# A change to a kernel

A Trainium2 kernel in raw Bass. Each change is traced through the code before it is run; then its result is given, and at the end why.

## The inputs

From the reference program:

~~~python
D_MODEL = 1024
BATCH = 1
SEQ = 256
DEPTH = 1
DEC_BATCH = 1
DEC_SEQ = 64
PAST_LEN = 256
CHUNK = 64
EPS = 1e-6
GDN_HEADS = 4
GDN_DK = 128
GDN_DV = 128
CONV_W = 4
GDN_QK = GDN_HEADS * GDN_DK
GDN_VW = GDN_HEADS * GDN_DV
CONV_DIM = 2 * GDN_QK + GDN_VW
MLA_HEADS = 4
Q_RANK = 384
KV_RANK = 256
NOPE_DIM = 128
ROPE_DIM = 64
V_DIM = 128
QK_DIM = NOPE_DIM + ROPE_DIM
ROPE_THETA = 10000.0
Q_BLOCK = 128
MIX_WIDTH = GDN_VW + MLA_HEADS * V_DIM
IN_WIDTH = CONV_DIM + GDN_VW + 2 * GDN_HEADS + Q_RANK + KV_RANK + ROPE_DIM
N_MEM = 256
MEM_HEADS = 4
MEM_HEAD_DIM = 128
N_EXPERTS = 32
TOP_K = 4
D_FF = D_MODEL
SWIGLU_ALPHA = 1.702
SWIGLU_LIMIT = 7.0
MOE_BLOCK = 128
kernel_name = 'hybrid_gdn_mla_memxattn_moe_stream_step'
F32 = jnp.float32
~~~

The reference program's inputs, by name, type and shape:

~~~text
x_prompt: float32 [1, 256, 1024]
x_sample: float32 [1, 64, 1024]
cache_kv_latent: float32 [1, 1, 256, 256]
cache_k_rope: float32 [1, 1, 256, 64]
state_gdn: float32 [1, 1, 4, 128, 128]
state_conv: float32 [1, 1, 3, 1536]
cache_mem_k: float32 [1, 1, 256, 4, 128]
cache_mem_v: float32 [1, 1, 256, 4, 128]
mem_prompt: float32 [1, 256, 1024]
norm_mix: float32 [1, 1024]
w_in: float32 [1, 1024, 2760]
conv_w: float32 [1, 4, 1536]
a_log: float32 [1, 4]
dt_bias: float32 [1, 4]
gdn_norm: float32 [1, 128]
q_a_norm: float32 [1, 384]
w_qb: float32 [1, 384, 768]
kv_a_norm: float32 [1, 256]
w_kvb: float32 [1, 256, 1024]
q_norm: float32 [1, 192]
k_nope_norm: float32 [1, 128]
k_rope_norm: float32 [1, 64]
w_out: float32 [1, 1024, 1024]
norm_mem: float32 [1, 1024]
mem_norm: float32 [1, 1024]
w_mq: float32 [1, 1024, 512]
w_mk: float32 [1, 1024, 512]
w_mv: float32 [1, 1024, 512]
mq_norm: float32 [1, 128]
mk_norm: float32 [1, 128]
w_mo: float32 [1, 512, 1024]
norm_ffn: float32 [1, 1024]
w_router: float32 [1, 1024, 32]
b_router: float32 [1, 32]
w_gu: float32 [1, 32, 1024, 2048]
b_gu: float32 [1, 32, 2048]
w_down: float32 [1, 32, 1024, 1024]
b_down: float32 [1, 32, 1024]
~~~

## The kernel

This version passes the check below. Parts that the changes do not touch are left out, as marked.

~~~python
from contextlib import ExitStack
import numpy as np
import concourse.bass as bass
from concourse import mybir
F32 = mybir.dt.float32
BF16 = mybir.dt.bfloat16
I32 = mybir.dt.int32
ALU = mybir.AluOpType
ACT = mybir.ActivationFunctionType
AX = mybir.AxisListType.X
P = 128
D = 1024
KD = D // P
SEQ, DEC, PAST = 256, 64, 256
T = SEQ + DEC
TB = (T + P - 1) // P
CH = 64
NC = T // CH
CONV_DIM, CW = 1536, 4
NU, NZ = CONV_DIM // P, 4
H, HD = 4, 128
Q_RANK, KV_RANK, ROPE = 384, 256, 64
QK = HD + ROPE
# ... lines 24 to 26 left out
CLW = Q_RANK + KV_RANK + ROPE
NKEY = SEQ + PAST + DEC
# ... lines 29 to 41 left out
def constants():
# ... lines 43 to 53 left out
    half = ROPE // 2
# ... lines 55 to 66 left out
def trunk_kernel(nc, x_prompt, x_sample, cache_kv_latent, cache_k_rope, state_gdn, state_conv, cache_mem_k,
# ... lines 68 to 72 left out
    with ctx:
# ... lines 74 to 76 left out
        def sem(name):
            if name not in sems:
                sems[name] = ctx.enter_context(nc.semaphore(name))
            return sems[name]
        ONCE = {
            "tensor": ["ab_tr", "gcum_mm", "gbc_mm", "sum_mm", "lg_mm", "rank_mm", "cnt_mm", "gt_tr", "start_mm",
# ... lines 83 to 90 stand in the diff
            return sem(next(engine for engine in ONCE if name in ONCE[engine]) + "_events")
        def at(name):
            engine = next(engine for engine in ONCE if name in ONCE[engine])
            return sem(engine + "_events"), ONCE[engine].index(name) + 1
# ... lines 95 to 97 left out
        W = sb("weights", 24576)
        V = sb("stream", 8192)
        R = sb("small_weights", 4352)
        X = sb("x", TB * D)
        XS = sb("scaled", TB * D)
        HM = sb("hT", KD * T)
        KV = sb("mem_kv", 4096)
        CO = sb("const", C_N)
        GN = sb("gain_rows", 768)
        GC = sb("gain_cols", 64)
        SM = sb("stats", 480)
        PS = [ctx.enter_context(nc.psum_tensor(f"bank{i}", [P, 512], F32)) for i in range(8)]
# ... lines 110 to 114 left out
        cos = CO[:, C_COS:C_COS + 96].rearrange("p (b f) -> p b f", b=TB)
        sin = CO[:, C_SIN:C_SIN + 96].rearrange("p (b f) -> p b f", b=TB)
        minus_half = CO[:, C_MH:C_MH + 1]
        amask = CO[:, C_AM:C_AM + P]
        g_kva, g_q, g_kr, g_mk = GN[:, 0:256], GN[:, 256:448], GN[:, 448:512], GN[:, 512:640]
# ... lines 120 to 122 left out
        c_qa, c_kn, c_gdn, c_mq = GC[:, 32:35], GC[:, 35:36], GC[:, 36:37], GC[:, 37:38]
# ... lines 124 to 132 left out
        cl = V[:, 5192:5192 + TB * CLW].rearrange("p (b n) -> p b n", b=TB)
# ... lines 134 to 156 left out
        ktok = W[0:CH, 5120:7680].rearrange("p (c n) -> p c n", c=NC)
# ... lines 158 to 167 left out
        cqT = W[:, 15360:16320].rearrange("p (k t) -> p k t", k=3)
        latT = HM[:, 1280:2432].rearrange("p (k t) -> p k t", k=2)
        kT = W[:, 16384:18688].rearrange("p (h t) -> p h t", h=H)
        vk = W[:, 18688:21248].rearrange("p (b n) -> p b n", b=5)
        qTn = W[:, 21248:22528].rearrange("p (h t) -> p h t", h=H)
        qTr = W[0:ROPE, 22528:23808].rearrange("p (h t) -> p h t", h=H)
        kpeT = W[0:ROPE, 23808:24384]
        gstate = X[:, 0:1024].rearrange("p (s n) -> p s n", s=2)
        qraw = X[:, 1024:1792]
        lat_past = X[:, 1792:2304].rearrange("p (b n) -> p b n", b=2)
        kpe_past = X[:, 2304:2432].rearrange("p (b n) -> p b n", b=2)
        otok = X[0:CH, 2432:2944]
        vnew = XS[0:CH, 2560:3072]
        gb = SM[0:CH, 160:200].rearrange("p (c n) -> p c n", c=NC)
        gts = SM[0:CH, 200:220]
        beta = SM[0:CH, 220:240]
# ... lines 184 to 187 left out
        t20b = SM[0:CH, 320:340]
        eal = SM[0:CH, 340:344]
        st = SM[:, 344:364]
        ssq = SM[:, 364:376]
        eglast = SM[:, 380:400]
# ... lines 193 to 203 stand in the diff
        cs_out = XS[0:3, :].rearrange("p (s n) -> p s n", s=2)
        wmq_sb = W[:, 16384:20480].rearrange("p (k n) -> p k n", k=KD)
        wmo_sb = W[:, 20480:24576].rearrange("p (k n) -> p k n", k=4)
        gu_sb = W[:, 0:16384].rearrange("p (k n) -> p k n", k=KD)
        dn_sb = W[:, 16384:24576].rearrange("p (k n) -> p k n", k=KD)
# ... lines 209 to 247 left out
        def bcast(ap, shape, *axes):
            for a in axes:
                ap = ap.unsqueeze(a)
# ... lines 251 to 257 stand in the diff
            for b in range(TB):
                rows = P if b < 2 else DEC
                qs = slice(b * P, b * P + rows)
                ks = slice(0, (b + 1) * P) if b < 2 else slice(SEQ, NKEY)
                vs = [vk[:, i, h * P:(h + 1) * P] for i in range(b + 1)] if b < 2 else \
                    [vk[:, 2, h * P:(h + 1) * P], vk[:, 3, h * P:(h + 1) * P], vk[0:DEC, 4, h * P:(h + 1) * P]]
                mla_units.append((rows, [(qTn[:, h, qs], kT[:, h, ks]), (qTr[:, h, qs], kpeT[:, ks])],
                                  ks.stop - ks.start, b < 2, vs, hT[:, H + h, qs]))
# ... lines 266 to 271 stand in the diff
        def _(sp):
            def load(dst, src, name):
                sp.dma_start(dst, src).then_inc(sem(name), 16)
            def k_major(w, k0, k1):
                return w[k0 * P:k1 * P, :].rearrange("(k p) n -> p k n", p=P)
            def b_major(a):
# ... lines 278 to 283 stand in the diff
            load(x3[:, 0:2, :], b_major(x_prompt[0]), "ld_x")
            load(x3[0:DEC, 2, :], x_sample[0], "ld_x")
            for n in range(2):
                load(w_in_sb[:, 4 * n:4 * n + 4, :], k_major(w_in[0], 4 * n, 4 * n + 4), f"ld_win{n}")
            load(wqb_sb, k_major(w_qb[0], 0, 3), "ld_wq")
# ... lines 289 to 297 left out
            sp.dma_start(b_major(p_mk[0, 0].rearrange("t h d -> t (h d)")), mk_out).then_inc(sem("st_mk"), 16)
            sp.wait_ge(sem("mv_ready"), 2)
            sp.dma_start(b_major(p_mv[0, 0].rearrange("t h d -> t (h d)")), vm_p).then_inc(sem("st_out"), 16)
            sp.wait_ge(sem("state_new"), 4)
            sp.dma_start(p_s[0, 0].rearrange("h k v -> k h v"), gstate[:, 0, :].rearrange("p (h v) -> p h v", h=H))\
              .then_inc(sem("st_state"), 16)
            sp.wait_ge(sem("state_new"), 5)
            sp.dma_start(s_s[0, 0].rearrange("h k v -> k h v"), gstate[:, 1, :].rearrange("p (h v) -> p h v", h=H))\
              .then_inc(sem("st_state"), 16)
            sp.wait_ge(*at("lat_ready"))
            sp.dma_start(b_major(p_lat[0, 0]), cl[:, 0:2, 384:640]).then_inc(sem("st_lat"), 16)
            sp.dma_start(s_lat[0, 0], cl[0:DEC, 2, 384:640]).then_inc(sem("st_lat"), 16)
            sp.wait_ge(*at("kpe_ready"))
            sp.dma_start(b_major(p_kpe[0, 0]), cl[:, 0:2, 640:704]).then_inc(sem("st_lat"), 16)
            sp.dma_start(s_kpe[0, 0], cl[0:DEC, 2, 640:704]).then_inc(sem("st_lat"), 16)
            sp.wait_ge(sem("gdn_mix"), NC)
            sp.wait_ge(sem("st_lat"), 64)
            sp.wait_ge(sem("cl_tr"), 7)
# ... lines 316 to 361 left out
            for j in range(NC):
                dst = yp[0, j * CH:(j + 1) * CH, :] if j < SEQ // CH else ys[0]
                for half in range(2):
                    sp.dma_start(dst[:, 512 * half:512 * half + 512], yacc[64 * half:64 * half + 64, j, :])\
                      .then_inc(sem("st_out"), 16)
            for name, n in (("st_state", 2), ("st_lat", 4), ("st_conv", 2), ("st_mk", 1), ("st_out", 1 + 2 * NC)):
# ... lines 368 to 374 stand in the diff
                done[0] += 1
                pool.tensor_tensor(tile, tile, minus_half[0:tile.shape[0], :].broadcast_to(list(tile.shape)), ALU.pow).then_inc(sem("root_ready"), 1)
            def head_roots(n, rows, heads):
                for _ in range(n):
                    root(st[0:rows, 0:heads])
            root(st[:, 0:2])
# ... lines 381 to 395 stand in the diff
            def run(out, in_, func=ACT.Copy, **kw):
                return act.activation(out, in_, func, **kw)
            act.dma_start(conv7[0:3, :], state_conv[0, 0]).then_inc(sem("ld_rows"), 16)
            act.dma_start(conv7[3:7, :], conv_w[0]).then_inc(sem("ld_rows"), 16)
            for src, r0, nr in ((norm_mix, 0, 8), (norm_mem, 8, 8), (mem_norm, 16, 8), (norm_ffn, 24, 8),
                                (q_a_norm, 32, 3), (k_nope_norm, 35, 1), (gdn_norm, 36, 1), (mq_norm, 37, 1)):
                act.dma_start(g_rows[r0:r0 + nr, :], src[0].rearrange("(k p) -> k p", p=P)).then_inc(sem("ld_rows"), 16)
            for src, c0, n in ((kv_a_norm, 0, 256), (q_norm, 256, 192), (k_rope_norm, 448, 64), (mk_norm, 512, 128),
                               (b_router, 640, 32), (dt_bias, 672, 4), (a_log, 676, 4)):
                act.dma_start(GN[:, c0:c0 + n], src.broadcast_to([P, n])).then_inc(sem("ld_gn"), 16)
            def squares(src, b, col, junk, tag):
                run(junk, src[:, b, :], ACT.Square, accum_out=ssq[:, col:col + 1]).then_inc(sem(tag), 1)
# ... lines 408 to 450 left out
            for f in range(NU + NZ + 3):
                if f <= NU + NZ:
                    act.wait_ge(sem("u_mm"), f + 1)
                    src = PS[2 + f % 3]
# ... lines 455 to 464 left out
            for n in range(2 * TB):
                b, half = n // 2, n % 2
# ... lines 467 to 469 left out
                run(cl[0:rows, b, c0:c1], PS[n % 2][0:rows, 0:c1 - c0]).then_inc(sem("cl_ev"), 1)
            act.wait_ge(*at("gb_ready"))
            run(beta.rearrange("p (c h) -> p c h", c=NC), gb[:, :, H:2 * H], ACT.Sigmoid).then_inc(mark("beta_ready"), 1)
# ... lines 473 to 475 left out
            run(t20b, t20b, ACT.Exp, scale=-1.0).then_inc(sem("sp_act"), 1)
# ... lines 477 to 479 left out
            run(egc, gcum, ACT.Exp).then_inc(mark("egc_ready"), 1)
# ... lines 481 to 483 left out
            m.then_inc(mark("ebc_ready"), 1)
            act.wait_ge(*at("diff_ready"))
# ... lines 486 to 488 left out
            run(sq8[:, :, 0:SEQ], upad[:, 0:8, 0:SEQ], ACT.Square).then_inc(sem("sq_ready"), 1)
            run(sq8[:, :, SEQ:T], upad[:, 0:8, SEQ + 3:SEQ + 3 + DEC], ACT.Square).then_inc(sem("sq_ready"), 1)
            act.wait_ge(sem("rows_tr"), NORM["x"] + KD)
            for n in range(2 * NC):
                c = n // 2
                act.wait_ge(sem("kv_tr"), n + 1)
                run((vtok if n % 2 else ktok)[:, c, :], PS[3 + n % 4][0:CH, :]).then_inc(sem("kv_ev"), 1)
# ... lines 496 to 499 left out
            act.wait_ge(*at("qg_ready"))
# ... lines 501 to 507 left out
            for c in range(NC):
# ... lines 509 to 553 stand in the diff
                        rows, terms, nkeys, masked, vs, out = units[n]
# ... lines 555 to 557 left out
                        run(prob[0:rows, n % 2, 0:nkeys], PS[n % 2][0:rows, 0:nkeys], ACT.Exp, scale=scale,
# ... lines 559 to 584 left out
            for k in range(KD):
                feature_major(k, (6, 7), "x2n", hT, None, c_mem, T)
            act.wait_ge(sem("rows_tr"), NORM["x2n"] + KD)
# ... lines 588 to 593 stand in the diff
                act.wait_ge(sem("qmT_tr"), b + 1)
                run(qmT[:, :, b * P:b * P + rows], PS[4 + b % 2][:, :].rearrange("p (h t) -> p h t", h=H)[:, :, 0:rows],
                    scale=c_mq).then_inc(sem("qmT_ev"), 1)
            attention("mem", mem_units, HD ** -0.5)
# ... lines 598 to 602 left out
            act.wait_ge(*at("top_ready"))
# ... lines 604 to 607 left out
            run(gateT, PS[3][0:E, 0:384]).then_inc(mark("gt_ev"), 1)
            for b in range(TB):
                run(xparts[:, b, 0, :], xs3[:, b, :]).then_inc(sem("part0"), 1)
            def turn(it):
                act.wait_ge(sem("gt_ready"), it + 1)
                run(sig_sb, gt_sb, ACT.Sigmoid, scale=ALPHA).then_inc(sem("sig_ready"), 1)
# ... lines 614 to 625 left out
        def _(pe):
            def mm(out, lhsT, rhs, start=True, stop=True):
                return pe.matmul(out, lhsT, rhs, start=start, stop=stop)
            def tr(out, in_):
                return pe.transpose(out, in_, ident[0:in_.shape[0], 0:in_.shape[0]])
# ... lines 631 to 638 left out
            pe.wait_ge(sem("ld_rows"), 160)
# ... lines 640 to 683 left out
            for n in range(2 * TB):
                b, half = n // 2, n % 2
# ... lines 686 to 688 left out
                    pe.wait_ge(sem("cl_ev"), n - 1)
# ... lines 690 to 703 left out
            pe.wait_ge(sem("cl_ev"), 2 * TB)
# ... lines 705 to 724 left out
            for n in range(2 * NC):
# ... lines 726 to 728 left out
                for h in range(H):
                    src = qkn[:, H + h, c * CH:(c + 1) * CH] if not isv else \
# ... lines 731 to 769 left out
            pe.wait_ge(*at("kneg_ready"))
            for c in range(NC):
                for h in range(H):
                    i = 4 * c + h
                    m = mm(PS[c // 2][:, 256 * (c % 2) + h * CH:256 * (c % 2) + (h + 1) * CH],
                           kneg[:, c, h * P:(h + 1) * P], TT2[:, i, 1, :])
                m.then_inc(sem("w_mm"), 1)
# ... lines 777 to 783 stand in the diff
                    pe.wait_ge(sem("state_new"), c)
                else:
                    pe.wait_ge(*at("state0"))
                for h in range(H):
                    hs, i = slice(h * P, (h + 1) * P), 4 * c + h
# ... lines 789 to 875 stand in the diff
                        rows, terms, nkeys, masked, vs, out = units[n]
                        if n >= 2:
                            pe.wait_ge(sem("att_ex"), ATT[tag] + n - 1)
                        for t, (q, k) in enumerate(terms):
# ... lines 880 to 891 left out
                    if n >= 2:
# ... lines 893 to 897 left out
                        for t, v in enumerate(vs):
                            kr = v.shape[0]
                            m = mm(PS[4 + u][:, 0:rows], v, probT[0:kr, u, t * P:t * P + rows], t == 0, t == len(vs) - 1)
# ... lines 901 to 906 stand in the diff
                s, q = n // 3, n % 3
# ... lines 908 to 912 left out
            def project(tag, lhs, w, nk, loads, banks):
                for n in range(2 * TB):
                    b, half = n // 2, n % 2
# ... lines 916 to 936 left out
            for b in range(TB):
                rows = P if b < 2 else DEC
                pe.wait_ge(sem("qm_ready"), b + 1)
# ... lines 940 to 973 left out
            for n in range(2 * TB):
                b, half = n // 2, n % 2
# ... lines 976 to 1053 left out
        def _(dve):
            steps = [0]
            def link(ins):
                steps[0] += 1
                ins.then_inc(sem("dve_step"), 1)
                dve.wait_ge(sem("dve_step"), steps[0])
            def tt(out, a, b, op):
                return dve.tensor_tensor(out, a, b, op)
# ... lines 1062 to 1070 left out
            def rstd(dst, sums, n):
                rooted(ts(dst, sums, 1.0 / n, EPS, ALU.mult, ALU.add))
            def head_norm(x, sq, rows, heads, width, gain=None):
                s = st[0:rows, 0:heads]
                link(tt(sq, x, x, ALU.mult))
                link(dve.tensor_reduce(s, sq, AX, ALU.add))
                rstd(s, s, width)
                last = tt(x, x, bcast(s, [rows, heads, width], 2), ALU.mult)
                if gain is not None:
# ... lines 1080 to 1085 stand in the diff
                tt(t[0], x1, c, ALU.mult)
                tt(t[1], x2, s, ALU.mult)
                tt(t[2], x2, c, ALU.mult)
                link(tt(t[3], x1, s, ALU.mult))
                tt(x1, t[0], t[1], ALU.subtract)
                return tt(x2, t[2], t[3], ALU.add)
# ... lines 1092 to 1095 left out
            for b in range(2):
                ts(mem3[:, b, :], mem3[:, b, :], st[:, b:b + 1]).then_inc(sem("mem_scaled"), 1)
# ... lines 1098 to 1114 left out
            dve.tensor_copy(upad[:, :, 3 + SEQ:6 + SEQ], convw[:, :, 0:3]).then_inc(mark("upad_ready"), 1)
            dve.wait_ge(*at("upad_ready"))
            dve.wait_ge(sem("x_scaled"), TB)
            dve.memset(gstate[:, 0, :], 0.0).then_inc(mark("state0"), 1)
# ... lines 1119 to 1151 left out
            for n, w in enumerate((8, 8, 4)):
                src = PS[n][0:CH, 0:CH * w].rearrange("p (n i) -> p n i", i=CH)
# ... lines 1154 to 1156 left out
            ts(decT, decT, 0.0, None, ALU.min).then_inc(mark("diff_ready"), 1)
            dve.tensor_copy(eglast, ebc[:, :, CH - 1])
            dve.wait_ge(sem("dec_exp"), 2)
            tt(decT, decT, bcast(u64, full, 1), ALU.mult).then_inc(mark("dec_ready"), 1)
# ... lines 1161 to 1170 left out
            dve.wait_ge(*at("dec_ready"))
# ... lines 1172 to 1174 left out
            for c in range(NC):
                cs = slice(4 * c, 4 * c + 4)
                dve.wait_ge(sem("kq_mm"), c + 1)
                src = PS[c % 3][0:CH, :].rearrange("p (h a i) -> p h a i", h=H, a=2)
                tt(KQ[:, cs, :], src[:, :, 0, :], decT[:, cs, :], ALU.mult)
                tt(MT[:, cs, :], src[:, :, 1, :], decT[:, cs, :], ALU.mult).then_inc(sem("kq_ev"), 1)
# ... lines 1181 to 1186 left out
            def level_mask(l):
                tt(cmasks[l % 2], MT, bcast(lvl_masks[:, l, :], full, 1), ALU.mult).then_inc(sem("cm_ready"), 1)
            level_mask(1)
            dve.wait_ge(sem("kq_mm"), NC)
            q4 = qkn[:, 0:H, :].rearrange("p h (c i) -> p h c i", c=NC)
            e4 = ebc.rearrange("p (c h) i -> p h c i", c=NC)
# ... lines 1193 to 1203 stand in the diff
                        dve.wait_ge(sem("t0_ev"), NC)
                    elif c == 0:
# ... lines 1206 to 1211 left out
            for c in range(NC):
                k4 = ktok[:, c, :].rearrange("p (h d) -> p h d", h=H)
                m = tt(kneg[:, c, :].rearrange("p (h d) -> p h d", h=H), k4,
                       bcast(egc[:, 4 * c:4 * c + 4], [CH, H, HD], 2), ALU.mult)
            link(m)
            ts(kneg, kneg, -1.0).then_inc(mark("kneg_ready"), 1)
            for c in range(NC):
# ... lines 1219 to 1277 stand in the diff
                        rows, terms, nkeys, masked, vs, out = units[n]
                        dve.wait_ge(sem("att_s"), ATT[tag] + n + 1)
# ... lines 1280 to 1286 left out
                        ts(a, a, -scale).then_inc(sem("att_mx"), 1)
# ... lines 1288 to 1300 left out
            def add_rows(tag, banks):
                for n in range(2 * TB):
                    b, half = n // 2, n % 2
# ... lines 1304 to 1306 left out
                    tt(xx, xx, PS[banks[n % len(banks)]][0:rows, :], ALU.add).then_inc(sem("res_add"), 1)
# ... lines 1308 to 1314 left out
            add_rows("x2", (0, 1, 2, 3))
            scale_rows("x2", 5)
# ... lines 1317 to 1324 stand in the diff
            link(dve.tensor_copy(bhi, braw))
            link(tt(braw, braw, bhi, ALU.subtract))
# ... lines 1327 to 1330 left out
            dve.tensor_copy(b3[64:96, :], braw[64:96, :]).then_inc(mark("b3_ready"), 1)
# ... lines 1332 to 1353 left out
            dve.memset(KV[:, 1206:1207], 0.0).then_inc(mark("mask_ready"), 1)
            dve.memset(KV[:, 1207:1208], 0.0).then_inc(mark("top_ready"), 1)
# ... lines 1356 to 1371 left out
            dve.tensor_reduce(tot, flags, AX, ALU.add).then_inc(mark("tot_ready"), 1)
            for n in range(2 * TB):
                b, half = n // 2, n % 2
# ... lines 1375 to 1406 left out
            def rows_back(it, g):
                dve.wait_ge(sem("slots_tr"), g + 1)
                src = PS[5][:, 0:TB * 64].bitcast(BF16)[:, 0:T].rearrange("p (j t) -> p j t", j=NC)
# ... lines 1410 to 1477 left out
~~~

## The check

Each version is built for the chip and then run in the instruction-level simulator with its race detector on. The run must end, and the outputs must be finite and agree with the reference within bounds. A version can fail by a data race, a semaphore race, a deadlock, NaN or inf, wrong values, a read of memory that it has not written, or a refusal by the build. The simulator fills memory that was never written with NaN and refuses most reads of bytes that still belong to an earlier tile. The race detector takes semaphore waits and drains, with what follows from them, as order. Queue order serves between TensorE's matmuls and transposes, except in the row-tile case below; on another engine it does not order a compute instruction's write after an earlier compute instruction's read, whatever the distance. It also counts as data races, when nothing orders them, two engines on one PSUM bank and 32-partition quadrant, reads included; two matmuls from different row tiles of one tiling mode into one bank and quadrant; and two Pool instructions in which different Q7 cores both read or both write the same 16 partitions, the cores being counted from each operand's start partition. A wait on an engine's compute instruction covers its earlier compute instructions. Most reads of SBUF or PSUM bytes last written under another tensor's name are refused, padding included.

## Change 1, to the kernel above

~~~diff
--- before.py
+++ after.py
@@ -83,8 +83,8 @@
                        "list_mm"],
             "scalar": ["beta_ready", "egc_ready", "ebc_ready", "kpe_ev", "gt_ev"],
             "vector": ["upad_ready", "state0", "gb_ready", "sp_abs", "g_ready", "g2_ready", "gcum_ready",
-                       "diff_ready", "dec_ready", "qg_ready", "kneg_ready", "kd_ready", "cq_ready", "lat_ready",
-                       "kpe_ready", "b3_ready", "mask_ready", "top_ready", "gate_ready", "tot_ready", "hot_ready",
+                       "diff_ready", "dec_ready", "qg_ready", "cq_ready", "lat_ready", "kpe_ready", "kneg_ready",
+                       "kd_ready", "b3_ready", "mask_ready", "top_ready", "gate_ready", "tot_ready", "hot_ready",
                        "list_ready", "y_final"],
         }
         def mark(name):
@@ -193,11 +193,10 @@
         amx = SM[:, 400:402]
         asum = SM[:, 402:404]
         arec = SM[:, 404:406]
+        head_ss = SM[:, 432:480].rearrange("p (n h) -> p n h", h=H)
         qk_ss = SM[:, 408:432]
         prob = R[:, 0:640].rearrange("p (u n) -> p u n", u=2)
         probT = R[:, 640:1024 + 384].rearrange("p (u n) -> p u n", u=2)
-        nrm_tmp = XS[:, 0:1024]
-        qtmp = R[:, 2304:3072]
         om = HM[:, 0:1280].rearrange("p (h t) -> p h t", h=H)
         qmraw = XS[:, 1024:1536]
         qmT = R[:, 1408:2688].rearrange("p (h t) -> p h t", h=H)
@@ -251,7 +250,7 @@
             return ap.broadcast_to(shape)
         def pieces(f):
             return [(upad[:, f, 0:SEQ], 0, SEQ), (upad[:, f, SEQ + 3:SEQ + 3 + DEC], SEQ, DEC)]
-        kraw = X[:, 1024:1536]
+        kraws = [X[:, 1024:1536], W[:, 1792:2304]]
         cmasks = [W[0:CH, 1280 * i:1280 * i + 1280].rearrange("p (n i) -> p n i", n=NP_) for i in range(2)]
         mla_units, mem_units = [], []
         for h in range(H):
@@ -266,6 +265,13 @@
                 km, vm = (km_p, vm_p) if b < 2 else (km_s, vm_s)
                 mem_units.append((rows, [(qmT[:, h, qs], km[:, h, :])], NMEM, False,
                                   [vm[:, i, h * P:(h + 1) * P] for i in range(2)], om[:, h, qs]))
+        MIX = [("a", 0), ("lat", 0), ("b", 0), ("q", 0), ("a", 1), ("out", 0), ("b", 1), ("q_norm", 0), ("q", 1),
+               ("a", 2), ("out", 1), ("b", 2), ("q_norm", 1), ("q", 2), ("a", 3), ("out", 2), ("b", 3),
+               ("q_norm", 2), ("k", 0), ("a", 4), ("out", 3), ("b", 4), ("k", 1), ("k_norm", 0), ("k", 2),
+               ("out", 4), ("k_norm", 1), ("k", 3), ("k_norm", 2), ("k", 4), ("k_norm", 3), ("k_norm", 4)]
+        taken_at = [({"b": "out", "q": "q_norm", "k": "k_norm"}[s], i) for s, i in MIX if s in ("b", "q", "k")]
+        used_at = [m for m in MIX if m[0] in ("out", "q_norm", "k_norm")]
+        HEAD_NORMS = [used_at.index(m) for m in taken_at] + [len(used_at) + b for b in range(TB)]
         ROOTS_QK = 5
         block = ctx.enter_context(nc.Block())
         @block.sync
@@ -278,6 +284,7 @@
                 return a.rearrange("(b p) n -> p b n", p=P)
             load(mem3, b_major(mem_prompt[0]), "ld_mem")
             load(CO[:, :], consts, "ld_const")
+            sp.wait_ge(sem("ld_rows"), 160)
             load(wmk_sb, k_major(w_mk[0], 0, KD), "ld_wmk")
             load(kcache, b_major(cache_mem_k[0, 0].rearrange("t h d -> t (h d)")), "ld_kcache")
             load(wmv_sb, k_major(w_mv[0], 0, KD), "ld_wmv")
@@ -368,7 +375,7 @@
                 sp.wait_ge(sem(name), 16 * n)
         @block.gpsimd
         def _(pool):
-            done = [0]
+            done, taken = [0], 0
             pool.wait_ge(sem("ld_const"), 16)
             def root(tile):
                 pool.wait_ge(sem("var_ready"), done[0] + 1)
@@ -381,15 +388,16 @@
             root(ssq[:, 0:3])
             head_roots(2, P, H)
             root(qk_ss)
-            head_roots(NC, CH, H)
-            head_roots(3, P, TB)
-            for rows in (P, P, DEC):
-                head_roots(1, rows, H)
-            for rows in (P, P, P, P, DEC):
-                head_roots(1, rows, H)
+            for n in range(3):
+                root(st[:, 0:TB])
+            for step, i in [s for s in MIX if s[0] in ("out", "q_norm", "k_norm")]:
+                rows = CH if step == "out" else (DEC if (step, i) in (("q_norm", 2), ("k_norm", 4)) else P)
+                root(head_ss[0:rows, HEAD_NORMS.index(taken) % 12, :])
+                taken += 1
             root(ssq[:, 5:8])
             for rows in (P, P, DEC):
-                head_roots(1, rows, H)
+                root(head_ss[0:rows, HEAD_NORMS.index(taken) % 12, :])
+                taken += 1
             root(ssq[:, 8:11])
         @block.scalar
         def _(act):
@@ -509,45 +517,80 @@
                 act.wait_ge(sem("w_mm"), min(c | 1, NC - 1) + 1)
                 run(wT[:, 4 * c:4 * c + 4, :], PS[c // 2][:, 256 * (c % 2):256 * (c % 2) + 256]
                     .rearrange("p (h i) -> p h i", h=H)).then_inc(sem("w_ev"), 1)
-            for c in range(NC):
+            events = [0]
+            def head_squares(srcs, rows, width, junk):
+                n = events[0]
+                if n:
+                    act.wait_ge(sem("act_step"), n)
+                for h, src in enumerate(srcs):
+                    m = run(junk[0:rows, width * h:width * (h + 1)], src, ACT.Square,
+                            accum_out=head_ss[0:rows, n % 12, h:h + 1])
+                m.then_inc(sem("act_step"), 1)
+                events[0] += 1
+            def scan_b(c):
                 act.wait_ge(sem("o_mm"), c + 1)
+                head_squares([PS[4][0:CH, h * P:(h + 1) * P] for h in range(H)], CH, HD, W[:, 512:1280])
                 if c:
                     act.wait_ge(sem("o_tr"), c)
                 run(otok, PS[4][0:CH, :]).then_inc(sem("o_copy"), 1)
-            for k in range(3):
-                act.wait_ge(sem("cl_tr"), k + 1)
-                run(cqT[:, k, :], PS[k % 2][:, 0:T], scale=c_qa[:, k:k + 1]).then_inc(sem("cq_ev"), 1)
-            for k in range(2):
-                act.wait_ge(sem("cl_tr"), 4 + k)
-                run(latT[:, k, 0:SEQ], PS[0][:, 0:SEQ])
-                run(latT[:, k, SEQ:NKEY], PS[1][:, 0:PAST + DEC]).then_inc(sem("lat_ev"), 1)
-            act.wait_ge(sem("cl_tr"), 7)
-            run(kpeT[:, 0:SEQ], PS[0][0:ROPE, 0:SEQ])
-            run(kpeT[:, SEQ:NKEY], PS[1][0:ROPE, 0:PAST + DEC]).then_inc(mark("kpe_ev"), 1)
-            act.wait_ge(sem("st_mk"), 16)
-            for b in range(TB):
-                rows = P if b < 2 else DEC
-                act.wait_ge(sem("q_mmla"), b + 1)
+            def latents():
+                for k in range(3):
+                    act.wait_ge(sem("cl_tr"), k + 1)
+                    run(cqT[:, k, :], PS[k % 2][:, 0:T], scale=c_qa[:, k:k + 1]).then_inc(sem("cq_ev"), 1)
+                for k in range(2):
+                    act.wait_ge(sem("cl_tr"), 4 + k)
+                    run(latT[:, k, 0:SEQ], PS[0][:, 0:SEQ])
+                    run(latT[:, k, SEQ:NKEY], PS[1][:, 0:PAST + DEC]).then_inc(sem("lat_ev"), 1)
+                act.wait_ge(sem("cl_tr"), 7)
+                run(kpeT[:, 0:SEQ], PS[2][0:ROPE, 0:SEQ])
+                run(kpeT[:, SEQ + PAST:NKEY], PS[2][0:ROPE, SEQ:T])
+                run(kpeT[:, SEQ:SEQ + PAST], PS[0][0:ROPE, 0:PAST]).then_inc(mark("kpe_ev"), 1)
+            def q_project(b):
+                rows = P if b < 2 else DEC
+                act.wait_ge(sem("q_proj"), b + 1)
+                head_squares([PS[h // 2][0:rows, QK * (h % 2):QK * (h % 2) + QK] for h in range(H)], rows, QK, W[:, 512:1280])
                 if b:
                     act.wait_ge(sem("qT_tr"), b)
+                else:
+                    act.wait_ge(sem("st_mk"), 16)
                 for half in range(2):
-                    m = run(qraw[0:rows, 384 * half:384 * half + 384], PS[2 + half][0:rows, 0:384])
+                    m = run(qraw[0:rows, 384 * half:384 * half + 384], PS[half][0:rows, 0:384])
                 m.then_inc(sem("q_ev"), 1)
+            def q_feature_major(b):
+                rows = P if b < 2 else DEC
                 act.wait_ge(sem("qT_tr"), b + 1)
-                run(qTn[:, :, b * P:b * P + rows], PS[4][:, :].rearrange("p (h t) -> p h t", h=H)[:, :, 0:rows])
-                run(qTr[:, :, b * P:b * P + rows], PS[5][0:ROPE, :].rearrange("p (h t) -> p h t", h=H)[:, :, 0:rows])\
+                run(qTn[:, :, b * P:b * P + rows], PS[2][:, :].rearrange("p (h t) -> p h t", h=H)[:, :, 0:rows])
+                run(qTr[:, :, b * P:b * P + rows], PS[7][0:ROPE, :].rearrange("p (h t) -> p h t", h=H)[:, :, 0:rows])\
                     .then_inc(sem("qT_ev"), 1)
-            for kb in range(5):
+            def kv_project(kb):
                 rows = P if kb < 4 else DEC
                 act.wait_ge(sem("kvl_mm"), 2 * kb + 1)
-                if kb:
-                    act.wait_ge(sem("kT_tr"), kb)
-                run(kraw[0:rows, :], PS[0][0:rows, :]).then_inc(sem("k_raw"), 1)
+                head_squares([PS[0][0:rows, h * P:(h + 1) * P] for h in range(H)], rows, HD, W[:, 512:1280])
+                if kb >= 2:
+                    act.wait_ge(sem("kT_tr"), kb - 1)
+                elif kb == 0:
+                    act.wait_ge(sem("qT_tr"), TB)
+                run(kraws[kb % 2][0:rows, :], PS[0][0:rows, :]).then_inc(sem("k_raw"), 1)
                 act.wait_ge(sem("kvl_mm"), 2 * kb + 2)
                 run(vk[0:rows, kb, :], PS[1][0:rows, :]).then_inc(sem("v_raw"), 1)
+            def k_feature_major(kb):
+                rows = P if kb < 4 else DEC
                 act.wait_ge(sem("kT_tr"), kb + 1)
-                run(kT[:, :, kb * P:kb * P + rows], PS[6][:, :].rearrange("p (h t) -> p h t", h=H)[:, :, 0:rows],
+                run(kT[:, :, kb * P:kb * P + rows], PS[2][:, :].rearrange("p (h t) -> p h t", h=H)[:, :, 0:rows],
                     scale=c_kn).then_inc(sem("kT_ev"), 1)
+            for step, i in MIX:
+                if step == "b":
+                    scan_b(i)
+                elif step == "lat":
+                    latents()
+                elif step == "q":
+                    q_project(i)
+                elif step == "q_norm":
+                    q_feature_major(i)
+                elif step == "k":
+                    kv_project(i)
+                elif step == "k_norm":
+                    k_feature_major(i)
             def attention(tag, units, scale):
                 for n in range(len(units) + 1):
                     if n < len(units):
@@ -588,6 +631,7 @@
             for b in range(TB):
                 rows = P if b < 2 else DEC
                 act.wait_ge(sem("qm_mm"), b + 1)
+                head_squares([PS[b][0:rows, h * P:(h + 1) * P] for h in range(H)], rows, HD, XS[:, 0:512])
                 if b:
                     act.wait_ge(sem("qmT_tr"), b)
                 run(qmraw[0:rows, :], PS[b][0:rows, :]).then_inc(sem("qm_ev"), 1)
@@ -777,7 +821,7 @@
             pe.wait_ge(sem("ld_state"), 16)
             pe.wait_ge(*at("qg_ready"))
             pe.wait_ge(*at("kd_ready"))
-            for c in range(NC):
+            def scan_a(c):
                 s = 0 if c < 4 else 1
                 pe.wait_ge(sem("w_ev"), c + 1)
                 if c:
@@ -789,87 +833,115 @@
                     mm(PS[3][0:CH, hs], TT2[:, i, 1, :], vtok[:, c, hs], True, False)
                     m = mm(PS[3][0:CH, hs], wT[:, i, :], gstate[:, s, hs], False, True)
                 m.then_inc(sem("vn_mm"), 1)
+            def scan_b(c):
+                s = 0 if c < 4 else 1
                 pe.wait_ge(sem("vn_ready"), c + 1)
                 if c:
                     pe.wait_ge(sem("o_copy"), c)
                 for h in range(H):
                     hs, i = slice(h * P, (h + 1) * P), 4 * c + h
-                    m = mm(PS[5][:, hs], ktok[:, c, hs], vnew[:, hs])
-                m.then_inc(sem("ds_mm"), 1)
-                for h in range(H):
-                    hs, i = slice(h * P, (h + 1) * P), 4 * c + h
+                    mm(PS[5][:, hs], ktok[:, c, hs], vnew[:, hs])
                     mm(PS[4][0:CH, hs], qkn[:, h, c * CH:(c + 1) * CH], gstate[:, s, hs], True, False)
                     m = mm(PS[4][0:CH, hs], KQ[:, i, :], vnew[:, hs], False, True)
                 m.then_inc(sem("o_mm"), 1)
+            def scan_out(c):
                 pe.wait_ge(sem("o_norm"), c + 1)
+                if c:
+                    pe.wait_ge(sem("gdn_mix"), c)
                 for h in range(H):
                     m = tr(PS[6][:, h * CH:(h + 1) * CH], otok[:, h * P:(h + 1) * P])
                 m.then_inc(sem("o_tr"), 1)
-            pe.wait_ge(*at("cq_ready"))
-            pe.wait_ge(sem("w_ev"), NC)
-            for k in range(3):
-                if k >= 2:
-                    pe.wait_ge(sem("cq_ev"), k - 1)
-                for b in range(TB):
-                    m = tr(PS[k % 2][:, b * P:(b + 1) * P], cl[:, b, k * P:(k + 1) * P])
-                m.then_inc(sem("cl_tr"), 1)
-            pe.wait_ge(sem("cq_ev"), 3)
-            pe.wait_ge(*at("lat_ready"))
-            pe.wait_ge(sem("ld_past"), 32)
-            for k in range(2):
-                cs = slice(384 + k * P, 384 + (k + 1) * P)
-                if k:
-                    pe.wait_ge(sem("lat_ev"), 1)
+            def latents():
+                pe.wait_ge(*at("cq_ready"))
+                pe.wait_ge(sem("w_ev"), NC)
+                for k in range(3):
+                    if k >= 2:
+                        pe.wait_ge(sem("cq_ev"), k - 1)
+                    for b in range(TB):
+                        m = tr(PS[k % 2][:, b * P:(b + 1) * P], cl[:, b, k * P:(k + 1) * P])
+                    m.then_inc(sem("cl_tr"), 1)
+                pe.wait_ge(sem("cq_ev"), 3)
+                pe.wait_ge(*at("lat_ready"))
+                pe.wait_ge(sem("ld_past"), 32)
+                for k in range(2):
+                    cs = slice(384 + k * P, 384 + (k + 1) * P)
+                    if k:
+                        pe.wait_ge(sem("lat_ev"), 1)
+                    for b in range(2):
+                        tr(PS[0][:, b * P:(b + 1) * P], cl[:, b, cs])
+                    for b in range(2):
+                        tr(PS[1][:, b * P:(b + 1) * P], lat_past[:, b, k * P:(k + 1) * P])
+                    tr(PS[1][:, 256:320], cl[0:DEC, 2, cs]).then_inc(sem("cl_tr"), 1)
+                pe.wait_ge(*at("kpe_ready"))
                 for b in range(2):
-                    tr(PS[0][:, b * P:(b + 1) * P], cl[:, b, cs])
+                    tr(PS[2][0:ROPE, b * P:(b + 1) * P], cl[:, b, 640:704])
+                tr(PS[2][0:ROPE, 256:320], cl[0:DEC, 2, 640:704])
+                pe.wait_ge(sem("lat_ev"), 2)
                 for b in range(2):
-                    tr(PS[1][:, b * P:(b + 1) * P], lat_past[:, b, k * P:(k + 1) * P])
-                tr(PS[1][:, 256:320], cl[0:DEC, 2, cs]).then_inc(sem("cl_tr"), 1)
-            pe.wait_ge(*at("kpe_ready"))
-            pe.wait_ge(sem("lat_ev"), 2)
-            for b in range(2):
-                tr(PS[0][0:ROPE, b * P:(b + 1) * P], cl[:, b, 640:704])
-            for b in range(2):
-                tr(PS[1][0:ROPE, b * P:(b + 1) * P], kpe_past[:, b, :])
-            tr(PS[1][0:ROPE, 256:320], cl[0:DEC, 2, 640:704]).then_inc(sem("cl_tr"), 2)
-            pe.wait_ge(sem("ld_wq"), 32)
-            pe.wait_ge(sem("gdn_mix"), NC)
-            for b in range(TB):
+                    m = tr(PS[0][0:ROPE, b * P:(b + 1) * P], kpe_past[:, b, :])
+                m.then_inc(sem("cl_tr"), 2)
+            def q_project(b):
                 rows = P if b < 2 else DEC
                 if b:
                     pe.wait_ge(sem("q_ev"), b)
+                else:
+                    pe.wait_ge(sem("ld_wq"), 32)
+                    pe.wait_ge(*at("kpe_ev"))
                 for half in range(2):
                     for k in range(3):
-                        m = mm(PS[2 + half][0:rows, 0:384], cqT[:, k, b * P:b * P + rows],
+                        m = mm(PS[half][0:rows, 0:384], cqT[:, k, b * P:b * P + rows],
                                wqb_sb[:, k, 384 * half:384 * half + 384], k == 0, k == 2)
-                m.then_inc(sem("q_mmla"), 1)
+                m.then_inc(sem("q_proj"), 1)
+            def q_feature_major(b):
+                rows = P if b < 2 else DEC
                 pe.wait_ge(sem("q_ready"), b + 1)
                 if b:
                     pe.wait_ge(sem("qT_ev"), b)
                 for h in range(H):
-                    tr(PS[4][:, h * P:h * P + rows], qraw[0:rows, h * QK:h * QK + P])
+                    tr(PS[2][:, h * P:h * P + rows], qraw[0:rows, h * QK:h * QK + P])
                 for h in range(H):
-                    m = tr(PS[5][0:ROPE, h * P:h * P + rows], qraw[0:rows, h * QK + P:(h + 1) * QK])
+                    m = tr(PS[7][0:ROPE, h * P:h * P + rows], qraw[0:rows, h * QK + P:(h + 1) * QK])
                 m.then_inc(sem("qT_tr"), 1)
-            pe.wait_ge(*at("kpe_ev"))
-            pe.wait_ge(sem("qT_ev"), TB)
             wk4 = wkvb_sb.rearrange("p k (h n) -> p k h n", h=H)
-            for kb in range(5):
+            def kv_project(kb):
                 rows = P if kb < 4 else DEC
                 if kb:
                     pe.wait_ge(sem("k_raw"), kb)
                     pe.wait_ge(sem("v_raw"), kb)
+                else:
+                    pe.wait_ge(sem("q_ev"), TB)
                 for part in range(2):
                     for k in range(2):
                         m = mm(PS[part][0:rows, :].rearrange("p (h n) -> p h n", h=H),
                                latT[:, k, kb * P:kb * P + rows], wk4[:, k, :, part * P:(part + 1) * P], k == 0, k == 1)
                     m.then_inc(sem("kvl_mm"), 1)
+            def k_feature_major(kb):
+                rows = P if kb < 4 else DEC
                 pe.wait_ge(sem("k_norm"), kb + 1)
                 if kb:
                     pe.wait_ge(sem("kT_ev"), kb)
+                else:
+                    pe.wait_ge(sem("qT_ev"), TB)
                 for h in range(H):
-                    m = tr(PS[6][:, h * P:h * P + rows], kraw[0:rows, h * P:(h + 1) * P])
+                    m = tr(PS[2][:, h * P:h * P + rows], kraws[kb % 2][0:rows, h * P:(h + 1) * P])
                 m.then_inc(sem("kT_tr"), 1)
+            for step, i in MIX:
+                if step == "a":
+                    scan_a(i)
+                elif step == "b":
+                    scan_b(i)
+                elif step == "out":
+                    scan_out(i)
+                elif step == "lat":
+                    latents()
+                elif step == "q":
+                    q_project(i)
+                elif step == "q_norm":
+                    q_feature_major(i)
+                elif step == "k":
+                    kv_project(i)
+                else:
+                    k_feature_major(i)
             def attention(tag, units):
                 for n in range(len(units) + 2):
                     if n < len(units):
@@ -901,6 +973,8 @@
                         m.then_inc(sem("att_pv"), 1)
             pe.wait_ge(sem("kT_ev"), 5)
             pe.wait_ge(sem("v_raw"), 5)
+            pe.wait_ge(sem("state_new"), NC)
+            pe.wait_ge(sem("gdn_mix"), NC)
             attention("mla", mla_units)
             pe.wait_ge(sem("att_o"), ATT["mem"])
             for n in range(6):
@@ -1080,6 +1154,17 @@
                     link(last)
                     last = tt(x, x, bcast(gain, [rows, heads, width], 1), ALU.mult)
                 return last
+            scaled = [0]
+            def scale_heads(x, rows, width, gain=None):
+                n = HEAD_NORMS.index(scaled[0])
+                scaled[0] += 1
+                s = head_ss[0:rows, n % 12, :]
+                rstd(s, s, width)
+                last = tt(x, x, bcast(s, [rows, H, width], 2), ALU.mult)
+                if gain is not None:
+                    link(last)
+                    last = tt(x, x, bcast(gain, [rows, H, width], 1), ALU.mult)
+                return last
             def rope(x, c, s, t):
                 h = ROPE // 2
                 x1, x2 = x[:, :, 0:h], x[:, :, h:ROPE]
@@ -1193,11 +1278,26 @@
             for h in range(H):
                 m = tt(q4[:, h], q4[:, h], e4[:, h], ALU.mult)
             m.then_inc(mark("qg_ready"), 1)
+            def latent_norm(l):
+                sq = HM[:, 0:1152].rearrange("p (b n) -> p b n", b=TB)
+                if l == 1:
+                    dve.wait_ge(sem("cl_ev"), 2 * TB)
+                    head_norm(cl[:, :, 0:384], sq, P, TB, Q_RANK).then_inc(mark("cq_ready"), 1)
+                    dve.wait_ge(*at("cq_ready"))
+                elif l == 2:
+                    head_norm(cl[:, :, 384:640], sq[:, :, 0:256], P, TB, KV_RANK, g_kva).then_inc(mark("lat_ready"), 1)
+                    dve.wait_ge(*at("lat_ready"))
+                else:
+                    link(head_norm(cl[:, :, 640:704], sq[:, :, 0:64], P, TB, ROPE, g_kr))
+                    t = [HM[:, 1152 + 96 * i:1152 + 96 * i + 96].rearrange("p (n f) -> p n f", n=TB) for i in range(4)]
+                    rope(cl[:, :, 640:704], cos, sin, t).then_inc(mark("kpe_ready"), 1)
             for l in range(1, len(LEVELS)):
                 if l + 1 < len(LEVELS):
                     if l > 1:
                         dve.wait_ge(sem("p_mm"), NC * (l - 1))
                     level_mask(l + 1)
+                if l <= 3:
+                    latent_norm(l)
                 for c in range(NC):
                     dve.wait_ge(sem("q_mm"), NC * (l - 1) + c + 1)
                     if c == 0 and l == 1:
@@ -1219,59 +1319,59 @@
                 k4 = ktok[:, c, :].rearrange("p (h d) -> p h d", h=H)
                 m = tt(k4, k4, bcast(kds[:, 4 * c:4 * c + 4], [CH, H, HD], 2), ALU.mult)
             m.then_inc(mark("kd_ready"), 1)
-            for c in range(NC):
-                s = 0 if c < 4 else 1
-                ps = slice(4 * c, 4 * c + 4)
+            def temps(tile, rows, n):
+                return [tile[0:rows, 128 * i:128 * i + 32 * n].rearrange("p (n f) -> p n f", n=n) for i in range(4)]
+            def scan_a(c):
                 dve.wait_ge(sem("vn_mm"), c + 1)
                 if c:
                     dve.wait_ge(sem("o_mm"), c)
                 tt(vnew.rearrange("p (h d) -> p h d", h=H), PS[3][0:CH, :].rearrange("p (h d) -> p h d", h=H),
-                   bcast(beta[:, ps], [CH, H, HD], 2), ALU.mult).then_inc(sem("vn_ready"), 1)
-                dve.wait_ge(sem("ds_mm"), c + 1)
+                   bcast(beta[:, 4 * c:4 * c + 4], [CH, H, HD], 2), ALU.mult).then_inc(sem("vn_ready"), 1)
+            def scan_b(c):
+                s = 0 if c < 4 else 1
                 dve.wait_ge(sem("o_mm"), c + 1)
                 if s:
                     dve.wait_ge(sem("ld_state"), 16)
-                g4 = gstate[:, s, :].rearrange("p (h d) -> p h d", h=H)
                 if c:
                     dve.wait_ge(sem("state_new"), c)
-                link(tt(g4, g4, bcast(eglast[:, ps], [P, H, HD], 2), ALU.mult))
-                tt(gstate[:, s, :], gstate[:, s, :], PS[5][:, :], ALU.add).then_inc(sem("state_new"), 1)
+                for h in range(H):
+                    g = gstate[:, s, h * P:(h + 1) * P]
+                    m = dve.scalar_tensor_tensor(g, g, eglast[:, 4 * c + h:4 * c + h + 1], PS[5][:, h * P:(h + 1) * P],
+                                                 ALU.mult, ALU.add)
+                m.then_inc(sem("state_new"), 1)
+            def scan_out(c):
                 dve.wait_ge(sem("o_copy"), c + 1)
-                if c == 0:
-                    dve.wait_ge(sem("w_mm"), NC)
-                head_norm(otok.rearrange("p (h d) -> p h d", h=H), W[0:CH, 0:512].rearrange("p (h d) -> p h d", h=H),
-                          CH, H, HD).then_inc(sem("o_norm"), 1)
+                scale_heads(otok.rearrange("p (h d) -> p h d", h=H), CH, HD).then_inc(sem("o_norm"), 1)
                 dve.wait_ge(sem("o_tr"), c + 1)
                 dve.scalar_tensor_tensor(hT[:, 0:H, c * CH:(c + 1) * CH],
                                          PS[6][:, 0:256].rearrange("p (h t) -> p h t", h=H), c_gdn,
                                          ztile[:, :, c * CH:(c + 1) * CH], ALU.mult, ALU.mult)\
                     .then_inc(sem("gdn_mix"), 1)
-            dve.wait_ge(sem("cl_ev"), 2 * TB)
-            sq = XS[:, 0:1152].rearrange("p (b n) -> p b n", b=TB)
-            head_norm(cl[:, :, 0:384], sq, P, TB, Q_RANK).then_inc(mark("cq_ready"), 1)
-            dve.wait_ge(*at("cq_ready"))
-            head_norm(cl[:, :, 384:640], sq[:, :, 0:256], P, TB, KV_RANK, g_kva).then_inc(mark("lat_ready"), 1)
-            dve.wait_ge(*at("lat_ready"))
-            link(head_norm(cl[:, :, 640:704], sq[:, :, 0:64], P, TB, ROPE, g_kr))
-            def temps(rows, n):
-                return [XS[0:rows, 1152 + 128 * i:1152 + 128 * i + 32 * n].rearrange("p (n f) -> p n f", n=n)
-                        for i in range(4)]
-            rope(cl[:, :, 640:704], cos, sin, temps(P, TB)).then_inc(mark("kpe_ready"), 1)
-            dve.wait_ge(*at("kpe_ready"))
-            for b in range(TB):
+            def q_norm(b):
                 rows = P if b < 2 else DEC
                 dve.wait_ge(sem("q_ev"), b + 1)
                 q4 = qraw[0:rows, :].rearrange("p (h n) -> p h n", h=H)
-                link(head_norm(q4, XS[0:rows, 0:768].rearrange("p (h n) -> p h n", h=H), rows, H, QK, g_q[0:rows, :]))
+                link(scale_heads(q4, rows, QK, g_q[0:rows, :]))
                 tab = [bcast(t[0:rows, b, :], [rows, H, 32], 1) for t in (cos, sin)]
-                rope(q4[:, :, P:QK], tab[0], tab[1], temps(rows, H)).then_inc(sem("q_ready"), 1)
+                rope(q4[:, :, P:QK], tab[0], tab[1], temps(W[:, 1280:1792], rows, H)).then_inc(sem("q_ready"), 1)
                 dve.wait_ge(sem("q_ready"), b + 1)
-            for kb in range(5):
+            def k_norm(kb):
                 rows = P if kb < 4 else DEC
                 dve.wait_ge(sem("k_raw"), kb + 1)
-                head_norm(kraw[0:rows, :].rearrange("p (h n) -> p h n", h=H),
-                          XS[0:rows, 0:512].rearrange("p (h n) -> p h n", h=H), rows, H, HD).then_inc(sem("k_norm"), 1)
-                dve.wait_ge(sem("k_norm"), kb + 1)
+                scale_heads(kraws[kb % 2][0:rows, :].rearrange("p (h n) -> p h n", h=H), rows, HD)\
+                    .then_inc(sem("k_norm"), 1)
+            dve.wait_ge(sem("w_mm"), NC)
+            for step, i in MIX:
+                if step == "a":
+                    scan_a(i)
+                elif step == "b":
+                    scan_b(i)
+                elif step == "out":
+                    scan_out(i)
+                elif step == "q_norm":
+                    q_norm(i)
+                elif step == "k_norm":
+                    k_norm(i)
             def attention(tag, units, scale):
                 for n in range(len(units) + 2):
                     if n < len(units):
@@ -1317,8 +1417,7 @@
             for b in range(TB):
                 rows = P if b < 2 else DEC
                 dve.wait_ge(sem("qm_ev"), b + 1)
-                head_norm(qmraw[0:rows, :].rearrange("p (h n) -> p h n", h=H),
-                          XS[0:rows, 0:512].rearrange("p (h n) -> p h n", h=H), rows, H, HD).then_inc(sem("qm_ready"), 1)
+                scale_heads(qmraw[0:rows, :].rearrange("p (h n) -> p h n", h=H), rows, HD).then_inc(sem("qm_ready"), 1)
                 dve.wait_ge(sem("qm_ready"), b + 1)
             attention("mem", mem_units, HD ** -0.5)
             dve.wait_ge(sem("ld_bias"), 64)
~~~

### Trace

1. Hunks in order:
 - ONCE: `cq_ready`, `lat_ready`, `kpe_ready` move ahead of `kneg_ready`, `kd_ready`.
 - Views: `head_ss` = SM 432:480 (12 slots of 4) is new; `nrm_tmp` and `qtmp` go; `kraws` = X 1024:1536 and W 1792:2304.
 - `MIX` and `HEAD_NORMS` are new.
 - SP: a wait for `ld_rows` 160.
 - Pool: a new root order.
 - ACT: squares with `accum_out`, junk in W 512:1280 or XS 0:512; the scan, latent, q and k steps interleave.
 - PE: the same interleave; kpe, qT and kT transposes move to banks 0, 2 and 7; `ds_mm` goes, `q_mmla` becomes `q_proj`.
 - DVE: `latent_norm` inside the level loop, `scale_heads`, a fused state update, temps in W 1280:1792.

2. Event order. `at()` takes its count from the list position. DVE marks `qg_ready`, then cq, lat and kpe at l = 1, 2, 3, then `kneg_ready` and `kd_ready` after the loop. The new list says the same, provided `LEVELS` has at least four entries. Its definition is left out.

3. Do slot numbers agree on three engines? ACT events follow MIX's b/q/k: b0=0, q0=1, b1=2, q1=3, b2=4, q2=5, b3=6, k0=7, b4=8, k1=9, k2=10, k3=11, k4=12. Uses run out0, out1's predecessor `q_norm` 0, and so on. In full they are out0, qn0, out1, qn1, out2, qn2, out3, kn0, out4, kn1, kn2, kn3, kn4. That is 13 uses, so mem takes 13 to 15. `HEAD_NORMS.index(1)` gives event 1 (q0), and `index(7)` gives event 7 (k0). Pool and DVE both index by use number. Pool's rows are CH for out and DEC for (q_norm,2) and (k_norm,4), matching DVE.

4. Slot reuse: event 12 writes slot 0. ACT is then past `kvl_mm` 9, whose matmul follows PE's wait for `k_norm` 3, a DVE instruction long after out0. Events 13 to 15 reuse slots 1 to 3 after attention. Pool roots before the mix are three `st[:,0:TB]`, in the order of the three latent norms. After it come `ssq[:,5:8]`, three heads and `ssq[:,8:11]`, which is DVE's order.

5. Could the squares race on their junk? Each call waits for `act_step` n, the previous call's last instruction, and its four heads write disjoint columns (4·192 = 768 ends at 1280). W 0:2560 held `cmasks`. ACT's first square follows `o_mm` 1, and PE is then past `kd_ready`, so the level work is finished. Temps end at 1280+512 = 1792, exactly where `kraws[1]` begins. DVE reads a slot only after `o_copy`, `q_ev`, `k_raw` or `qm_ev`, later ACT instructions that cover the squares.

6. Latent norm in HM. sq takes 0:1152 and rope temps end at 1152+384 = 1536, overlapping `latT` from 1280. Could ACT write `latT` while rope still reads? PE reaches `latents` only after `kd_ready`, which follows `kpe_ready`; `cl_tr` 4 follows that. The later `gdn_mix` write into 1152:1280 waits for `o_copy`, which depends on the same PE wait. sq and st reuse is separated by `link`, the `cq_ready` wait and the `lat_ready` wait. Earlier hT readers on PE are covered by DVE's wait for `cl_ev` 2·TB before the first norm. Whether a hidden view also lives in HM then is not printed.

7. Latent banks. w_mm used banks 0 to 2; `w_ev` NC frees them. kpe for prompt and sample goes to bank 2, and past to bank 0 after `lat_ev` 2. ACT copies PS2 256:320 to kpeT 512:576 and PS0 0:256 to kpeT 256:512, which keeps the old key order. `cl_tr` sums to 3+2+2 = 7. q_project(0) waits for `kpe_ev` before rewriting banks 0 and 1.

8. Scan by hand. c=0: PE a0 fills bank 3, DVE sets `vn_ready` 1, PE b0 fills banks 5 and 4 and sets `o_mm` 1. Bank 4's four head groups each close before the next starts, with bank 5 matmuls between, so a zero-region clear harms nothing. c=1: a1 waits for `state_new` 1, covering DVE's bank 5 read; b1 waits for `o_copy` 1, covering ACT's squares and copy of bank 4. Removing `ds_mm` loses nothing, because bank 5's matmuls precede the last one that increments `o_mm`. c=4: gstate half 1 after `ld_state`; SP stores half 0 at count 4. vnew is rewritten only after `o_mm` c.

9. The state update `scalar_tensor_tensor(g, g, eglast[...], PS5...)` has one PSUM input, one SBUF input and a [P,1] scalar. The Trainium skill's PSUM page allows at most one tensor input from PSUM, so the operands are legal. Heads write disjoint columns in place.

10. Bank 6: PE out waits for `gdn_mix` c, so DVE's read is over. otok: ACT waits for `o_tr` c before rewriting. Banks 2 and 7: `qT_ev` b guards each reuse; the first k transpose waits for `qT_ev` TB. Banks 0 and 1: `q_ev` TB, then `k_raw`/`v_raw` kb.

11. kraws: kb=0 waits for `qT_tr` TB (it overlaps qraw); kb=1 is a fresh W range; kb=2 waits for `kT_tr` 1, kb=4 for `kT_tr` 3. q temps on DVE are reused after `q_ready` b+1.

12. Is there a cycle? ACT b1 needs `o_tr` 1, and PE's out0 precedes b1. DVE out0 needs `o_tr` 1, while PE's out0 needs only `o_norm` 1. ACT k2 needs `kT_tr` 1, which it has already waited for in kn0. PE kn0 needs DVE kn0, placed after b4 on both. PE out4 needs `o_norm` 5, which DVE issues after kn0. `st_mk` is issued by SP before its state waits. The added `ld_rows` wait needs ACT's ten initial DMAs, which wait on nothing. No cycle shows.

13. SP's later loads follow `gdn_mix` NC, `st_lat` 64 and `cl_tr` 7, but their destinations are left out. If one touched W 512:2304 it would meet the new junk. `gu_sb` covers that range, yet its load conditions are unprinted. V, where cl lies, fits these waits.

14. Attention: PE now waits for `state_new` and `gdn_mix` NC, and `kT_ev` 5 covers ACT's earlier bank reads. Mem squares use XS 0:512 after `rows_tr` for x2n, so the scaled rows have been transposed.

15. Weighing: no printed line yields a fault. The riskiest new access is ACT's early `latT` write over the rope temps, closed by PE's `pe.wait_ge(*at("kd_ready"))`. What remains is overlap with unprinted views or SP loads. The forecast is a pass.

Verdict before the run: it passes the check (chance of passing: 77 in 100).

### Result

The version passed the check.

## Why change 1 passed

A near version deadlocked:

~~~text
DeadlockException: Deadlock detected!
simulate(): machine quiescent with 17 timeline(s) still parked — deadlock:
  core 0 I-1780: parked on SemWait { wait: SyncWait { sync_type: semaphore, id: 227, ant_name: Some("tt_ev"), wait_mode: sem_ge_imm, wait_value: Some(1), wait_reg: None }, receive_overhead_ns: 12 }
  core 0 I-3681: parked on SemWait { wait: SyncWait { sync_type: semaphore, id: 121, ant_name: Some("vector_events"), wait_mode: sem_ge_imm, wait_value: Some(13), wait_reg: None }, receive_overhead_ns: 11 }
[cut]
~~~

From that version to this one:

~~~diff
--- before.py
+++ after.py
@@ -84,6 +84,6 @@
             "scalar": ["beta_ready", "egc_ready", "ebc_ready", "kpe_ev", "gt_ev"],
             "vector": ["upad_ready", "state0", "gb_ready", "sp_abs", "g_ready", "g2_ready", "gcum_ready",
-                       "diff_ready", "dec_ready", "qg_ready", "kneg_ready", "kd_ready", "cq_ready", "lat_ready",
-                       "kpe_ready", "b3_ready", "mask_ready", "top_ready", "gate_ready", "tot_ready", "hot_ready",
+                       "diff_ready", "dec_ready", "qg_ready", "cq_ready", "lat_ready", "kpe_ready", "kneg_ready",
+                       "kd_ready", "b3_ready", "mask_ready", "top_ready", "gate_ready", "tot_ready", "hot_ready",
                        "list_ready", "y_final"],
         }
~~~

`at()` turns a name into its position in the `ONCE` list, so the list must match the order in which the engine marks its events. This rule comes from the code. The change moves `cq_ready`, `lat_ready` and `kpe_ready` into `latent_norm`, called in the level loop after `qg_ready` and before `kneg_ready` and `kd_ready`.

With the edited list, `qg_ready` is event 10, cq 11, lat 12, kpe 13, kneg 14 and kd 15. DVE's `dve.wait_ge(*at("cq_ready"))` therefore waits for 11, which the norm just marked supplies.

The near version kept the old list, where kneg is 11, kd 12 and cq 13. After `cq_ready` is marked the count is only 11, so DVE parks on 13. The two marks it lacks come later on its own queue. The message shows I-3681 parked on `vector_events` at 13, likely this wait. I-1780, parked on `tt_ev` at 1, is likely an engine stalled downstream; the lines for `tt_ev` are left out. The two lines of the list are the whole difference.

The new interleave also holds. The 13 uses in `MIX` match the events one for one, and `latT` is written only after PE's `pe.wait_ge(*at("kd_ready"))`, which comes after rope.

On a chip. No chip run of this version is shown, and a pass in the simulator leaves that open.

The trace in hindsight. The forecast was right. Step 2 decided it: it matched the list to the new mark order, though without computing the counts 11 to 15 or naming the self-wait that a stale list would cause. Recounted: 13 head-norm uses, ten row DMAs for 160, `cl_tr` 3+2+2 = 7.

Step 2's proviso on `LEVELS`, step 6's on hidden views in HM and step 13's on SP destinations rested on left-out lines. The pass settles that none of them breaks this version in the simulator.

To carry over. When marked work moves on an engine whose events share one semaphore counted by list position, check that the list follows the new issue order, starting with waits that the engine makes on its own marks.
